# A change to a kernel

A Trainium2 kernel in Tile. Each change is traced through the code before it is run; then its result is given, and at the end why.

## The inputs

From the reference program:

~~~python
D_MODEL = 2048
BATCH = 1
SEQ = 256
DEPTH = 1
DEC_BATCH = 8
DEC_SEQ = 1
PAST_LEN = 256
PAGE_SIZE = 128
N_HEADS = 8
HEAD_DIM = 128
KV_HEADS = 2
HPG = N_HEADS // KV_HEADS
ATTN_DIM = N_HEADS * HEAD_DIM
KV_DIM = KV_HEADS * HEAD_DIM
POOL_DIM = D_MODEL - ATTN_DIM
POOL_WINDOWS = (2, 4, 8, 16)
POOL_GROUPS = len(POOL_WINDOWS)
POOL_GW = POOL_DIM // POOL_GROUPS
POOL_BUF = max(POOL_WINDOWS) - 1
N_BRANCH = 3
PROJ_DIM = ATTN_DIM + 2 * N_BRANCH * KV_DIM + N_BRANCH * N_HEADS + POOL_DIM
ROT_DIM = HEAD_DIM // 4
ROPE_THETA = 500000.0
CMP_LEN = 32
CMP_STRIDE = 16
CMP_HID = HEAD_DIM
SEL_BLOCK = 64
SEL_TOPK = 16
WINDOW = 512
WIN_QBLK = 128
SEL_QBLK = 64
D_FF = 4 * D_MODEL
EPS = 1e-6
SCALE = HEAD_DIM ** -0.5
FORCE_SCORE = 1e4
NEG_INF = -1e30
kernel_name = 'nsa_pool_hybrid_step'
_drawn_inputs = setup_inputs
def setup_inputs(seed: int = 0) -> dict:
    key = jax.random.key(seed)
    ks = jax.random.split(key, 24)
    f32 = jnp.float32
    nrm = lambda k, shape, scale: jax.random.normal(k, shape, f32) * scale
    gain = lambda k: 1.0 + 0.05 * jax.random.normal(k, (DEPTH, D_MODEL), f32)
    n_pages = PAST_LEN // PAGE_SIZE
    n_used = DEC_BATCH * n_pages
    n_phys = n_used + max(1, n_used // 4)
    wb = min(WINDOW, PAST_LEN)
    page_table = jax.random.permutation(ks[5], n_phys)[:n_used].reshape(DEC_BATCH, n_pages).astype(jnp.int32)
    return {
        'x_prompt': nrm(ks[0], (BATCH, SEQ, D_MODEL), 1.0),
        'x_sample': nrm(ks[1], (DEC_BATCH, DEC_SEQ, D_MODEL), 1.0),
        'cache_kv': nrm(ks[2], (DEPTH, n_phys, PAGE_SIZE, 4, KV_HEADS, HEAD_DIM), 1.0),
        'state_win_kv': nrm(ks[3], (DEPTH, DEC_BATCH, wb, 2, KV_HEADS, HEAD_DIM), 1.0),
        'state_pool': nrm(ks[4], (DEPTH, DEC_BATCH, POOL_BUF, POOL_DIM), 1.0),
        'page_table': page_table,
        'norm_mix_pre': gain(ks[6]),
        'w_in': nrm(ks[7], (DEPTH, D_MODEL, PROJ_DIM), D_MODEL ** -0.5),
        'cmp_pos_k': nrm(ks[8], (DEPTH, CMP_LEN, HEAD_DIM), 0.1),
        'cmp_w1_k': nrm(ks[9], (DEPTH, CMP_LEN * HEAD_DIM, CMP_HID), (CMP_LEN * HEAD_DIM) ** -0.5),
        'cmp_w2_k': nrm(ks[10], (DEPTH, CMP_HID, HEAD_DIM), CMP_HID ** -0.5),
        'cmp_pos_v': nrm(ks[11], (DEPTH, CMP_LEN, HEAD_DIM), 0.1),
        'cmp_w1_v': nrm(ks[12], (DEPTH, CMP_LEN * HEAD_DIM, CMP_HID), (CMP_LEN * HEAD_DIM) ** -0.5),
        'cmp_w2_v': nrm(ks[13], (DEPTH, CMP_HID, HEAD_DIM), CMP_HID ** -0.5),
        'pool_w': nrm(ks[14], (DEPTH, POOL_GROUPS, POOL_GW, POOL_GW), POOL_GW ** -0.5),
        'pool_scale': 0.5 + 0.1 * jax.random.normal(ks[15], (DEPTH, POOL_DIM), f32),
        'w_o': nrm(ks[16], (DEPTH, D_MODEL, D_MODEL), D_MODEL ** -0.5),
        'norm_mix_post': gain(ks[17]),
        'norm_mlp_pre': gain(ks[18]),
        'w_up': nrm(ks[19], (DEPTH, D_MODEL, D_FF), D_MODEL ** -0.5),
        'w_down': nrm(ks[20], (DEPTH, D_FF, D_MODEL), D_FF ** -0.5),
        'norm_mlp_post': gain(ks[21]),
    }
def setup_inputs(seed=0):
    import zlib
    import numpy as np
    out = dict(_drawn_inputs(seed))
    spreads = {}
    factors = {'cmp_pos_k': 8.0}
    for name, (base, spread) in spreads.items():
        noise = np.random.default_rng([zlib.crc32(name.encode()), seed]).standard_normal(out[name].shape)
        drawn = base * np.exp(spread * noise) if base else spread * noise
        out[name] = __import__('jax').numpy.asarray(drawn.astype(out[name].dtype))
    for name, factor in factors.items():
        out[name] = (out[name] * factor).astype(out[name].dtype)
    return out
~~~

## The kernel

This version passes the check below. Parts that the changes do not touch are left out, as marked.

~~~python
from contextlib import ExitStack
import numpy as np
import concourse.bass as bass
import concourse.tile as tile
from concourse import mybir
from concourse._compat import with_exitstack
F32 = mybir.dt.float32
F32R = mybir.dt.float32r
I32 = mybir.dt.int32
AF = mybir.ActivationFunctionType
ALU = mybir.AluOpType
AX = mybir.AxisListType
# ... lines 13 to 18 left out
KT = D // 128
# ... lines 20 to 91 left out
def nsa_pool_step(ctx: ExitStack, tc: tile.TileContext, ins, outs):
    nc = tc.nc
    (x_p, x_s, cache, st_win, st_pool, ptab, g_mix_pre, w_in, pos_k, w1_k, w2_k, pos_v, w1_v, w2_v,
# ... lines 95 to 97 left out
    def pool(stack, name, bufs, side="left", **kw):
        return stack.enter_context(tc.tile_pool(name=name, bufs=bufs, side=side, reuse_waits="tile", **kw))
    PS = bass.MemoryType.PSUM
    const = pool(ctx, "const", 1)
    big = pool(ctx, "big", 1)
    wp = pool(ctx, "wp", 3)
    ps_main = pool(ctx, "ps_main", 4, space=PS)
# ... lines 105 to 107 left out
        return ps_main.tile([128, 512], F32, name="pm", tag="pm")
# ... lines 109 to 113 left out
    def C(name, rows=128):
        o, w = _OFF[name]
        return cs[:rows, o:o + w]
    ident = C("ident")
    zst, tst, hst, ast, mst = ExitStack(), ExitStack(), ExitStack(), ExitStack(), ExitStack()
    zp = pool(zst, "zp", 1, side="right")
    tp = pool(tst, "tp", 2, side="right")
    hp = pool(hst, "hp", 1, side="right")
    h_hi = hp.tile([128, KT, T], F32R, name="h_hi")
    h_lo = hp.tile([128, KT, T], F32R, name="h_lo")
    xT = big.tile([128, KT, T], F32, name="xT", tag="X")
    allk = list(range(KT))
    plan, raws, halves = [], {}, {}
    done = {"dma": 0, "conv": 0}
    more = {"from": 0, "to": 0}
    def chunk(src, a, b):
        plan.append((src, a, b))
        return len(plan) - 1
    def dma_to(n):
        while done["dma"] < min(n, len(plan)):
            i = done["dma"]
            src, a, b = plan[i]
            raw = wp.tile([128, 2048], F32, name="raw", tag="raw")
            dst = raw[:, :a * b].rearrange("p (a b) -> p a b", a=a)
            if i == 0:
                for h in range(2):
                    s_ = slice(h * (a // 2), (h + 1) * (a // 2))
                    nc.sync.dma_start(dst[:, s_], src[:, s_])
            else:
                nc.sync.dma_start(dst, src)
            raws[i] = raw
            done["dma"] += 1
    def conv_to(h):
        while done["conv"] <= min(h, 2 * len(plan) - 1):
            i, j = divmod(done["conv"], 2)
            dma_to(i + 1)
            _, a, b = plan[i]
            hw = a * b // 2
# ... lines 152 to 159 stand in the diff
            nc.scalar.activation(wh, r, AF.Copy)
            nc.vector.tensor_tensor(wl, r, wh.bitcast(F32), op=ALU.subtract)
            halves[done["conv"]] = (wh.rearrange("p (a b) -> p a b", b=b), wl.rearrange("p (a b) -> p a b", b=b))
            done["conv"] += 1
            if j == 1:
                dma_to(i + 4)
    def mm3(out, wh, wl, xh, xl, first, last):
        nc.tensor.matmul(out, wh, xh, start=first, stop=False)
        nc.tensor.matmul(out, wh, xl, start=False, stop=False)
        nc.tensor.matmul(out, wl, xh, start=False, stop=last)
# ... lines 170 to 176 stand in the diff
            for h in range(2):
                if before:
                    before(2 * ci + h)
                hh = 2 * c + h
                conv_to(hh + 1)
                wh, wl = halves.pop(hh)
                for m in range(4):
                    s = slice(m * 128, (m + 1) * 128)
                    for k in range(2):
# ... lines 186 to 192 stand in the diff
                    yield
    clock = {"now": 0, "n": 0}
    waiting = []
    def later(d, fn):
        waiting.append((clock["now"] + d, clock["n"], fn))
        clock["n"] += 1
    def tick():
        clock["now"] += 1
        due = sorted(w for w in waiting if w[0] <= clock["now"])
        waiting[:] = [w for w in waiting if w[0] > clock["now"]]
        for _, _, fn in due:
            fn()
    def flush():
        while waiting:
            tick()
    def run(main, fill=None, ratio=1.0):
        acc_ = 0.0
        for _ in main:
            tick()
            acc_ += ratio
            while fill is not None and acc_ >= 1.0:
                acc_ -= 1.0
                if next(fill, "end") == "end":
                    fill = None
    def idle(n):
        for _ in range(n):
            yield
    def chain(*gens):
        for g_ in gens:
            yield from g_
# ... lines 223 to 227 left out
        live = {"a": a, "b": b}
# ... lines 229 to 241 left out
    z_kvw = lin_plan(w_in, 0, 2048, allk)
    z_u0 = lin_plan(w_in, 0, 2584, allk)
    cv = [chunk(w1_v[0, c * 2048:(c + 1) * 2048, :].rearrange("(k p) f -> p k f", p=128), 16, 128) for c in range(2)]
    z_u1 = lin_plan(w_in, 0, 3096, allk)
# ... lines 246 to 249 left out
    o_pool = [lin_plan(w_o, 0, 512 * q, list(range(8, 16))) for q in range(4)]
    o_attn = [lin_plan(w_o, 0, 512 * q, list(range(8))) for q in range(4)]
    NFC = DFF // 128 // FFC
    ups, downs = [], []
    for fc in range(NFC):
        ups.append([lin_plan(w_up, 0, fc * FFC * 128 + 512 * q, allk) for q in range(FFC // 4)])
        downs.append([lin_plan(w_down, fc * FFC * 128, 512 * q, list(range(FFC))) for q in range(4)])
    xr = [big.tile([128, 2, 2, 512], F32, name=f"xr{i}", tag=f"C{i}") for i in range(2)]
    xs_rows = tp.tile([128, 128], F32, name="xs_rows", tag="xs_rows", bufs=1)
    g_rows = tp.tile([72, 128], F32, name="g_rows", tag="g_rows", bufs=1)
    x_pieces = x_p[0].rearrange("(i p) (c f) -> p c i f", p=128, f=512)
    def load_x(c):
        nc.sync.dma_start(xr[c // 2][:, c % 2], x_pieces[:, c])
    def g_load(i):
        gv = (g_mix_pre, g_mix_post, g_mlp_pre, g_mlp_post, pool_sc)[i]
        n = 8 if i == 4 else 16
        nc.sync.dma_start(g_rows[16 * i:16 * i + n, :], gv.rearrange("o (k p) -> (o k) p", p=128))
    load_x(0)
    nc.scalar.dma_start(cs[:, :128], cst[:, :128])
    g_load(0)
    nc.scalar.dma_start(xs_rows, x_s.rearrange("b o (c p) -> (b o c) p", p=128))
    dma_to(1)
    load_x(1)
    dma_to(2)
    load_x(2)
    load_x(3)
    dma_to(3)
    for i in range(1, 5):
        g_load(i)
# ... lines 279 to 284 stand in the diff
    nc.vector.memset(warm, 1.0)
    nc.scalar.activation(warm[:, 0:1], warm[:, 1:2], AF.Sqrt)
    ss = const.tile([128, 10], F32, name="ss")
    nc.vector.memset(ss, 0.0)
    gains = const.tile([128, 72], F32, name="gains")
    g1, g2, g3, g4, gsc = (gains[:, 0:16], gains[:, 16:32], gains[:, 32:48], gains[:, 48:64], gains[:, 64:72])
    def gain_columns(a, b):
        pg = pacc("pP")
        nc.tensor.transpose(pg[:, :b], g_rows[:b, :], ident[:b, :b])
        nc.vector.tensor_copy(gains[:, a:b], pg[:, a:b])
    def x_transposes(j):
        px = pmisc()
        for k in range(2):
            for i in range(2):
                kt = 2 * j + k
                c, f = divmod(kt, 4)
                nc.tensor.transpose(px[:, k * 256 + i * 128:k * 256 + (i + 1) * 128],
                                    xr[c // 2][:, c % 2, i, f * 128:(f + 1) * 128], ident)
        nc.vector.tensor_copy(xT[:, 2 * j:2 * j + 2, 0:SEQ], px.rearrange("p (k t) -> p k t", k=2))
    def x_parts(j):
        for k in range(2):
            kt = 2 * j + k
            nc.scalar.activation(h_hi[:, kt, :], xT[:, kt, :], AF.Copy, scale=g1[:, kt:kt + 1])
        for k in range(2):
            kt = 2 * j + k
            nc.vector.scalar_tensor_tensor(h_lo[:, kt, :], xT[:, kt, :], g1[:, kt:kt + 1],
                                           h_hi[:, kt, :].bitcast(F32), op0=ALU.mult, op1=ALU.subtract)
    def x_squares(c):
        for i in range(2):
            src = xr[c // 2][:, c % 2, i, :]
            nc.scalar.activation(src, src, AF.Square, accum_out=ss[:, 4 * i + c:4 * i + c + 1])
# ... lines 316 to 320 left out
    conv_to(0)
    x_parts(0)
    conv_to(1)
# ... lines 324 to 328 left out
    def rstd_of(dst, src, v):
        a, b = v
        nc.vector.tensor_scalar(a, src, 1.0 / D, EPS, op0=ALU.mult, op1=ALU.add)
# ... lines 332 to 337 left out
    def first_norm():
        nc.scalar.activation(xs_rows, xs_rows, AF.Square, accum_out=ss[:, 8:9])
        s2 = tp.tile([128, 3], F32, name="s2t", tag="s2t", bufs=1)
        nc.vector.memset(s2[:, 2:3], 1.0)
        yield
        pr2 = pmisc()
        nc.tensor.matmul(pr2[:8, 0:1], C("tok16"), ss[:, 8:9], start=True, stop=True)
        nc.vector.tensor_reduce(s2[:, 0:2], ss[:, 0:8].rearrange("p (i c) -> p i c", i=2), axis=AX.X, op=ALU.add)
        nc.vector.tensor_copy(s2[:8, 2:3], pr2[:8, 0:1])
        rstd_of(rtok, s2, (rvs[:, 0, 0:3], rvs[:, 1, 0:3]))
        nc.vector.tensor_scalar(nrtok, rtok, -1.0, None, op0=ALU.mult)
        dg = tp.tile([128, T], F32, name="dg", tag="hx", bufs=1)
        for i in range(3):
            w = 128 if i < 2 else NB
            nc.vector.tensor_scalar(dg[:, i * 128:i * 128 + w], ident[:, :w], rtok[:, i:i + 1], None, op0=ALU.mult)
        yield from idle(3)
        pr = pmisc()
        nc.tensor.matmul(pr[:, :T], ones, dg, start=True, stop=True)
        nc.vector.tensor_copy(rB, pr[:, :T])
        gain_columns(16, 72)
        yield
        nc.gpsimd.tensor_tensor(zc[:, 0:2, :], zc[:, 0:2, :], rB[:, None, :].to_broadcast([128, 2, T]), op=ALU.mult)
        nc.gpsimd.tensor_tensor(zc[:, 2:4, :], zc[:, 2:4, :], rB[:, None, :].to_broadcast([128, 2, T]), op=ALU.mult)
        yield
    zq = [zp.tile([128, 4, T], F32, name=f"zq{i}") for i in range(2)]
    zc = zp.tile([128, 4, T], F32, name="zc")
    kx = zp.tile([128, 2, 16 + T], F32, name="kx")
    zvs = zp.tile([128, 2, T], F32, name="zvs")
    zw = zp.tile([128, 4, T], F32, name="zw")
    def z_evac(dst):
        def f(m, ps):
            nc.vector.tensor_tensor(dst(m), ps[:, :T], rB, op=ALU.mult)
        return f
    half_swap = list(range(16, 32)) + list(range(16))
    cosb, sinb = C("cos", 32), C("sin", 32)
    def rope(v):
        sw = tp.tile([128, 2, T], F32, name="sw", tag="sm", bufs=2)[:32]
# ... lines 375 to 382 left out
    def page_rows(dst, b, page, slot):
        nc.sync.dma_start(dst, cache[0, bass.ds(pages[2 * b + page], 1), :, slot].rearrange("o p g d -> p (o g d)"))
    gw = tp.tile([128, KT, 32], F32, name="gw", tag="gw", bufs=1)
    G = const.tile([128, 3, 24], F32, name="G")
    def gates():
        nc.vector.tensor_tensor(gw, gw, g1[:, :, None].to_broadcast([128, KT, 32]), op=ALU.mult)
        pgt = pmisc()
        for i in range(4):
            for j in range(4):
                nc.tensor.matmul(pgt[32 * j:32 * j + 32, :T], gw[:, 4 * i + j, :], xT[:, 4 * i + j, :],
                                 start=i == 0, stop=i == 3)
            if i % 2:
                yield
        gT = tp.tile([128, T], F32, name="gT", tag="sm", bufs=2)
        nc.vector.tensor_copy(gT, pgt[:, :T])
        yield
        for i, (a, n) in enumerate(((0, 128), (128, 128), (256, 8))):
            pz = pmisc()
            nc.tensor.matmul(pz[:n, :24], gT[:, a:a + n], C("sumsel")[:, :24], start=True, stop=True)
            nc.scalar.activation(G[:n, i, :], pz[:n, :24], AF.Exp, scale=nrtok[:n, i:i + 1])
            nc.vector.tensor_scalar(G[:n, i, :], G[:n, i, :], 1.0, None, op0=ALU.add)
            nc.vector.reciprocal(G[:n, i, :], G[:n, i, :])
            yield
    kcS = zp.tile([128, 256], F32, name="kcS")
    vcR = zp.tile([128, 2, 128], F32, name="vcR")
    vcP = zp.tile([16, 2, 128], F32, name="vcP")
    def split(dst_h, dst_l, src):
        nc.scalar.activation(dst_h, src, AF.Copy)
        nc.vector.tensor_tensor(dst_l, src, dst_h.bitcast(F32), op=ALU.subtract)
    def cmp_tiles():
# ... lines 413 to 419 stand in the diff
        def load():
            b = len(loaded)
            if b < NB:
                rows = tp.tile([128, 2, 256], F32, name="rows", tag="s2", bufs=5)
# ... lines 424 to 431 stand in the diff
        pp = pmisc()
        nc.tensor.transpose(pp[:, :32], pe, ident[:32, :32])
        o = [r[:, :, 288:290].rearrange("p r h -> p h r") for r in (Rh, Rl)]
        split(o[0], o[1], pp[:, :32].rearrange("p (h r) -> p h r", h=2))
        yield
        for b in range(NB):
            load()
            rows = loaded[b]
            pp = pmisc()
            for g in range(2):
                for page in range(2):
                    o = g * 256 + page * 128
                    nc.tensor.transpose(pp[:, o:o + 128], rows[:, page, g * 128:(g + 1) * 128], ident)
            o = [r[:, :, 0:256].rearrange("p r (g x) -> p g x r", g=2)[:, :, 16 * b:16 * b + 16, :] for r in (Rh, Rl)]
            split(o[0], o[1], pp.rearrange("p (g x r) -> p g x r", g=2, r=16))
            yield
    def cmp_prompt(Rh, Rl, zt):
        for g in range(2):
            c0 = 256 + 16 * g
            o = [r[:, :, c0:c0 + 16].rearrange("p r c -> p c r") for r in (Rh, Rl)]
            split(o[0], o[1], zc[:, zt + g, 0:SEQ].rearrange("p (c r) -> p c r", r=16))
            yield
    def cmp_hidden(chunks, Rh, Rl, res):
        ph = pacc("pP")
        for c in range(2):
            for h in range(2):
                hh = 2 * chunks[c] + h
                conv_to(hh + 1)
                wh, wl = halves.pop(hh)
                s = slice(c, c + NCOL)
                for k in range(8):
                    i = 8 * h + k
                    mm3(ph[:, :NCOL], wh[:, k, :], wl[:, k, :], Rh[:, i, s], Rl[:, i, s],
                        c == 0 and i == 0, c == 1 and i == 15)
                    if k == 1:
                        conv_to(hh + 2)
# ... lines 468 to 476 stand in the diff
        nc.vector.tensor_copy(pb, ph[:, 288:289])
        nc.vector.tensor_scalar(hx, ph[:, :288], pb, None, op0=ALU.add)
        k0 = -2.0 * (2.0 / np.pi) ** 0.5
        nc.gpsimd.tensor_tensor(hu, hx, hx, op=ALU.mult)
# ... lines 481 to 493 stand in the diff
            nc.vector.tensor_copy(kcS, po[:, :256])
            nc.vector.tensor_copy(kx[:, :, 0:16], po[:, 256:288].rearrange("p (g c) -> p g c", g=2))
            yield
        else:
            for i in range(2):
                nc.tensor.matmul(po[:, i * 128:(i + 1) * 128], hx[:, i * 128:(i + 1) * 128], w2s,
                                 start=True, stop=True)
            nc.vector.tensor_copy(vcR, po[:, :256].rearrange("p (a d) -> p a d", a=2))
            yield
            po = pmisc()
            for i in range(2):
                nc.tensor.matmul(po[:16, i * 128:(i + 1) * 128], hx[:, 256 + 16 * i:272 + 16 * i], w2s,
                                 start=True, stop=True)
            nc.vector.tensor_copy(vcP, po[:16, :256].rearrange("p (a d) -> p a d", a=2))
            yield
    vrows = zp.tile([128, 2, 4, 128], F32, name="vrows")
    vnew = zp.tile([8, 4, 128], F32, name="vnew")
    def v_rows():
        tiles = [zvs[:, 0, :], zvs[:, 1, :], zw[:, 2, :], zw[:, 3, :]]
        for i in range(3):
            n, s = (128, slice(i * 128, (i + 1) * 128)) if i < 2 else (8, slice(SEQ, T))
            pp = pmisc()
            for m in range(4):
                nc.tensor.transpose(pp[:n, m * 128:(m + 1) * 128], tiles[m][:, s], ident)
            dst = vrows[:, i] if i < 2 else vnew
            nc.vector.tensor_copy(dst, pp[:n].rearrange("p (a d) -> p a d", a=4))
            if i < 2:
                nc.gpsimd.dma_start(kv_p[0, 0, s, 3], dst[:, 0:2, :])
                nc.gpsimd.dma_start(win_p[0, 0, s, 1], dst[:, 2:4, :])
# ... lines 523 to 526 left out
    def k_rows(stage):
        for which in range(2):
            if which == 0:
                tiles = [zc[:, m, :] for m in range(4)]
            else:
                tiles = [kx[:, 0, 16:], kx[:, 1, 16:], zw[:, 0, :], zw[:, 1, :]]
            for i in range(3):
                n, s = (128, slice(i * 128, (i + 1) * 128)) if i < 2 else (8, slice(SEQ, T))
                pp = pmisc()
                for m in range(4):
                    nc.tensor.transpose(pp[:n, m * 128:(m + 1) * 128], tiles[m][:, s], ident)
# ... lines 538 to 556 left out
    sp = tp.tile([128, 1024], F32, name="sp", tag="sp", bufs=1)
    dpart = {}
    def pool_diff(u, q):
        for cc in range(2):
            c = 2 * q + cc
            w = POOLW[c]
            uu = u[:, 2 * cc:2 * cc + 2, :]
            cur, sh = uu, 1
            while sh < w:
                nxt = tp.tile([128, 2, 272], F32, name="nxt", tag="sm", bufs=2)
                lo = 2 * sh - 1
                nc.gpsimd.tensor_tensor(nxt[:, :, lo:272], cur[:, :, lo:272], cur[:, :, lo - sh:272 - sh], op=ALU.add)
                cur = nxt
                sh *= 2
            yield
            pu = pmisc()
            for k in range(2):
                nc.tensor.matmul(pu[:, k * 8:(k + 1) * 8], sp[:120, (2 * c + k) * 128:(2 * c + k + 1) * 128],
                                 C("pw", 120)[:, c * 8:(c + 1) * 8], start=True, stop=True)
            d = tp.tile([128, 2, T], F32, name="d", tag="d", bufs=1)
            nc.vector.scalar_tensor_tensor(d[:, :, SEQ:T], uu[:, :, 272:272 + NB], 1.0 / w - 1.0,
                                           pu[:, :16].rearrange("p (k b) -> p k b", k=2), op0=ALU.mult, op1=ALU.add)
            yield
            nc.vector.scalar_tensor_tensor(d[:, :, 0:SEQ], cur[:, :, 16:272], 1.0 / w, uu[:, :, 16:272],
                                           op0=ALU.mult, op1=ALU.subtract)
            nc.vector.tensor_tensor(d[:, :, 0:16], cur[:, :, 16:32],
                                    C("inv")[:, None, 16 * c:16 * c + 16].to_broadcast([128, 2, 16]), op=ALU.mult)
            nc.vector.tensor_tensor(d[:, :, 0:16], d[:, :, 0:16], uu[:, :, 16:32], op=ALU.subtract)
            dh = tp.tile([128, 2, T], F32R, name="dh", tag="s2", bufs=5)
            dl = tp.tile([128, 2, T], F32R, name="dl", tag="s2", bufs=5)
            split(dh, dl, d)
            dpart[c] = (dh, dl)
            yield
        pp = pmisc()
        for m in range(4):
            nc.tensor.transpose(pp[:23, m * 128:(m + 1) * 128], u[:, m, 16 + 241:16 + T], ident)
        so = tp.tile([128, 512], F32, name="so", tag="d", bufs=1)[:23]
        nc.vector.tensor_copy(so, pp[:23])
        nc.gpsimd.dma_start(pool_p[0, 0, :, q * 512:(q + 1) * 512], so[0:15])
        nc.gpsimd.dma_start(pool_s[0, :, 14, q * 512:(q + 1) * 512], so[15:23])
        yield
    def pool_map(ch, q):
        for cc in range(2):
            c = 2 * q + cc
            hh = 2 * ch + cc
            conv_to(hh + 1)
            wh, wl = halves.pop(hh)
            dh, dl = dpart[c]
            for e in range(2):
                ps = pmain()
                for k in range(2):
                    s = slice(e * 128, (e + 1) * 128)
                    mm3(ps[:, :T], wh[:, k, s], wl[:, k, s], dh[:, k, :], dl[:, k, :], k == 0, k == 1)
                j = 2 * c + e
                def evac(j=j, ps=ps):
                    nc.scalar.activation(cc_hi[:, 8 + j, :], ps[:, :T], AF.Copy, scale=gsc[:, j:j + 1])
                    nc.vector.scalar_tensor_tensor(cc_lo[:, 8 + j, :], ps[:, :T], gsc[:, j:j + 1],
                                                   cc_hi[:, 8 + j, :].bitcast(F32), op0=ALU.mult, op1=ALU.subtract)
                later(1, evac)
                if e == 0:
                    conv_to(hh + 2)
                yield
    def scores(g, i, st):
        w = 128 * (i + 1)
        qs = slice(i * 128, (i + 1) * 128)
        mask = C("mk1") if i else C("mk0")
# ... lines 623 to 636 left out
        for e, kmat, width, mk in ((eS, kx[:, g, 0:16 + w], 16 + w, mask), (None, zw[:, g, 0:w], w, mask[:, 16:])):
# ... lines 638 to 658 left out
        yield from idle(3 if i else 1)
# ... lines 660 to 666 left out
        yield from idle(2)
    def values(g, i, st):
# ... lines 669 to 694 left out
        split(cc_hi[:, 4 * g:4 * g + 4, qs], cc_lo[:, 4 * g:4 * g + 4, qs], o)
        yield
    def prompt_attn():
        prev = None
        for g in range(2):
            for i in range(2):
                st = {}
                a = scores(g, i, st)
                if prev is None:
                    yield from a
                else:
                    yield from merge(a, prev, 14 if i else 10, 10 if not i else 6)
                prev = values(g, i, st)
        yield from prev
    def sample_attn():
# ... lines 710 to 735 left out
        nc.tensor.matmul(pw_[:, :24], C("ohb", 8), G[:8, 2, :], start=True, stop=True)
        gr = ap.tile([128, 2, 24], F32, name="gr", tag="gr", bufs=1)
        nc.vector.tensor_tensor(gr[:, 0, :], pw_[:, :24], C("gsel"), op=ALU.mult)
        nc.vector.tensor_tensor(gr[:, 1, :], pw_[:, :24], C("gselc"), op=ALU.mult)
# ... lines 740 to 755 left out
        nc.vector.tensor_tensor(ec, pS[:64, :256], C("c64", 64), op=ALU.add)
        yield
        yield from soft(ec, 64, 2)
# ... lines 759 to 799 left out
        for br in range(2):
            for g in range(2):
                p0 = 32 * (2 * br + g)
                nc.tensor.matmul(pN[p0:p0 + 32, 0:8], qs[:, 32 * g:32 * g + 32],
                                 zw[:, g, SEQ:T] if br else kx[:, g, 16 + SEQ:], start=True, stop=True)
        es = ap.tile([128, T], F32, name="es_s", tag="es_s", bufs=1)
        nc.scalar.activation(es[:, 0:256], pS[:, 0:256], AF.Copy)
        nc.vector.tensor_tensor(es[:, 256:T], pN[:, 0:8], C("smask"), op=ALU.add)
        yield
        yield from soft(es, 128, 0)
        yield from idle(2)
# ... lines 811 to 841 left out
        pf = pmisc()
        nc.tensor.matmul(pf[:, :64], o1, C("sel1"), start=True, stop=False)
        nc.tensor.matmul(pf[:, :64], oc, C("sel2", 64), start=False, stop=True)
        split(cc_hi[:, 0:8, SEQ:T], cc_lo[:, 0:8, SEQ:T], pf[:, :64].rearrange("p (h b) -> p h b", h=8))
        yield
    u = [None, None]
    def u_tile(q):
        def f(m):
            if m == 0:
                u[q] = tp.tile([128, 4, 16 + T], F32, name="u", tag="u", bufs=1)
                nc.gpsimd.memset(u[q][:, :, 0:16], 0.0)
            return u[q][:, m, 16:16 + T]
        return f
    def z_first(h):
        if h + 2 < KT // 2:
            x_transposes(h + 2)
            x_parts(h + 2)
        if h in (2, 4, 6, 7):
            x_squares((h - 1) // 2)
    def start_loads():
        load_pages()
        nc.gpsimd.memset(gw, 0.0)
        nc.sync.dma_start(gw[:, :, 0:24], w_in[0, :, 2560:2584].rearrange("(k p) f -> p k f", p=128))
        nc.sync.dma_start(sp[:120], st_pool.rearrange("o b j c -> (o b j) c"))
        yield
    def raw_evac(m, ps):
        nc.vector.tensor_copy(zc[:, m, :], ps[:, :T])
    def rope_quantum(v):
        rope(v)
# ... lines 871 to 885 stand in the diff
    drain(fill)
    res = []
# ... lines 888 to 895 stand in the diff
    run(linear(z_q0, h_hi, h_lo, z_evac(lambda m: zq[0][:, m, :])), fill, 0.5)
    drain(fill)
    rope(zq[0][:32, 0:2, :])
    rope(zq[0][:32, 2:4, :])
    run(pool_map(p_1, 1))
    run(linear(z_q1, h_hi, h_lo, z_evac(lambda m: zq[1][:, m, :])))
    rope(zq[1][:32, 0:2, :])
    rope(zq[1][:32, 2:4, :])
    hst.close()
    tst.close()
    mp = pool(ctx, "mp", 1)
    ap = pool(ast, "ap", 2, side="right")
    mT = mp.tile([128, KT, T], F32, name="mT", tag="M")
    qm = ap.tile([128, 2, 288], F32, name="qm", tag="qm", bufs=1)
    nc.gpsimd.memset(qm, 0.0)
    ptm = ap.tile([128, 4, 288], F32, name="ptm", tag="ptm", bufs=1)
    nc.gpsimd.memset(ptm, 0.0)
    def o_first(q):
        def f(m, ps):
            nc.scalar.activation(mT[:, 4 * q + m, :], ps[:, :T], AF.Copy)
        return f
    fill = merge(prompt_attn(), chain(idle(10), sample_attn()), 80, 56)
    run(chain(*[linear(o_pool[q], cc_hi, cc_lo, o_first(q)) for q in range(4)]), fill, 2.3)
    drain(fill)
    nc.scalar.activation(warm[:, 0:1], warm[:, 1:2], AF.Sqrt)
    ast.close()
    tq = pool(ctx, "tq", 3)
    h2p = pool(ctx, "h2p", 1)
    h2h = h2p.tile([128, KT, T], F32R, name="h2h")
    h2l = h2p.tile([128, KT, T], F32R, name="h2l")
    def new_acc(tag):
        a = tq.tile([128, T], F32, name="acc", tag=tag, bufs=1)
        nc.gpsimd.memset(a, 0.0)
        return a
    def square(src):
        sq = tq.tile([128, T], F32, name="sq", tag="sq", bufs=4)
        nc.scalar.activation(sq, src, AF.Square)
        return sq
    def accumulate(a, sq):
# ... lines 935 to 941 stand in the diff
            nc.vector.tensor_tensor(mT[:, j, :], mT[:, j, :], ps[:, :T], op=ALU.add)
            def sq():
                t_ = square(mT[:, j, :])
                if j < KT - 3:
                    later(1, lambda: accumulate(acc0, t_))
                else:
                    last["sq"].append(t_)
            later(1, sq)
        return f
    def feature_norm(parts, b1, b2):
        for i, a in enumerate((0, 128, T - 128)):
            for k, p in enumerate(parts):
                nc.tensor.matmul(b1[:, i:i + 1], p[:, a:a + 128], ones[:, 0:1], start=k == 0, stop=k == len(parts) - 1)
        r = tq.tile([128, 3], F32, name="r", tag="r3")
        rstd_of(r, b1[:, 0:3], (rvs[:, 0, 0:3], rvs[:, 1, 0:3]))
        dg = tq.tile([128, T], F32, name="t_", tag="t_")
        for i in range(3):
            w = 128 if i < 2 else NB
            nc.vector.tensor_scalar(dg[:, i * 128:i * 128 + w], ident[:, 128 - w:], r[:, i:i + 1], None, op0=ALU.mult)
# ... lines 961 to 984 stand in the diff
        if s < KT:
            t_ = tq.tile([128, T], F32, name="t_", tag="t_")
            nc.vector.scalar_tensor_tensor(t_, mT[:, s, :], g2[:, s:s + 1], rB2, op0=ALU.mult, op1=ALU.mult)
            eng = nc.vector if s < 2 or s % 2 else nc.gpsimd
            eng.tensor_tensor(xT[:, s, :], xT[:, s, :], t_, op=ALU.add)
        k = s - 1
        if 0 <= k < KT:
            nc.scalar.activation(h2h[:, k, :], xT[:, k, :], AF.Copy, scale=g3[:, k:k + 1])
            steps[k] = square(xT[:, k, :])
        k = s - 2
        if 0 <= k < KT:
            nc.vector.scalar_tensor_tensor(h2l[:, k, :], xT[:, k, :], g3[:, k:k + 1],
                                           h2h[:, k, :].bitcast(F32), op0=ALU.mult, op1=ALU.subtract)
            accumulate(acc1, steps.pop(k))
    m2 = mp.tile([128, KT, T], F32, name="m2", tag="M")
    rB3 = const.tile([128, T], F32, name="rB3", tag="rB")
    def h2_before(j):
        if j == 0:
            for s_ in range(6):
                h2_step(s_)
        for s_ in (2 * j + 6, 2 * j + 7):
            h2_step(s_)
    def second_norm():
        p2 = pacc("pP")
        yield from feature_norm((acc1,), pacc("pS"), p2)
        nc.vector.tensor_copy(rB3, p2[:, :T])
# ... lines 1011 to 1017 stand in the diff
        for kt in range(0, KT, 2):
            pp = pmisc()
            for k in range(2):
                for i in range(2):
                    nc.tensor.transpose(pp[:, i * 256 + k * 128:i * 256 + (k + 1) * 128],
                                        xT[:, kt + k, i * 128:(i + 1) * 128], ident)
            nc.vector.tensor_copy(rows["y"][:, :, kt * 128:(kt + 2) * 128], pp.rearrange("p (i c) -> p i c", i=2))
            yield
    def shift_rows():
        n = 255 * 512 // 16
        for b in range(NB):
            o = [bass.AP(tensor=t.tensor, offset=t.offset + (b * 256 + r0) * 512, ap=[[n, 16], [1, n]])
                 for t, r0 in ((win_s, 0), (st_win, 1))]
            nc.gpsimd.dma_start(o[0], o[1])
            yield
        nc.gpsimd.dma_start(pool_s[0, :, 0:14, :].rearrange("b j c -> b (j c)"),
                            st_pool[0, :, 1:15, :].rearrange("b j c -> b (j c)"))
        yield
    acc2 = None
    todo = []
    LAST = NFC - 1
    def out_rows():
        while True:
            if todo:
                j = todo.pop(0)
                pp = pmisc()
                for i in range(2):
                    nc.tensor.transpose(pp[:, i * 128:(i + 1) * 128], m2[:, j, i * 128:(i + 1) * 128], ident)
                nc.scalar.activation(rows["o"][:, :, j * 128:(j + 1) * 128],
                                     pp[:, :256].rearrange("p (i c) -> p i c", i=2), AF.Copy)
            yield
    for fc in range(NFC):
        ah = big.tile([128, FFC, T], F32R, name="ah", tag="C0")
        al = big.tile([128, FFC, T], F32R, name="al", tag="C1")
        def a_evac(q):
            def f(m, ps):
                j = 4 * q + m
                t_ = tq.tile([128, T], F32, name="t_", tag="t_")
                nc.vector.scalar_tensor_tensor(t_, ps[:, :T], 0.0, rB3, op0=ALU.max, op1=ALU.mult)
                def parts():
                    sq = square(t_)
# ... lines 1059 to 1063 left out
        fill = None
        for q in range(FFC // 4):
            first = fc == 0 and q == 0
            if first:
                fill = chain(idle(25), second_norm())
            if fc == 0 and q == 1:
                fill = y_rows()
            if fc == 1 and q == 0:
                fill = shift_rows()
            run(linear(ups[fc][q], h2h, h2l, a_evac(q), before=h2_before if first else None), fill,
# ... lines 1074 to 1077 left out
        def d_evac(q):
            def f(m, ps):
# ... lines 1080 to 1084 left out
                if fc == LAST:
                    def sq():
                        t_ = square(m2[:, j, :])
                        if j < KT - 3:
                            later(1, lambda: accumulate(acc2, t_))
                        else:
                            last["sq"].append(t_)
# ... lines 1092 to 1098 left out
        for q in range(4):
            run(linear(downs[fc][q], ah, al, d_evac(q)), rows_fill if fc == LAST else fill, 0.3)
# ... lines 1101 to 1116 left out
    tt = tq.tile([128, 128], F32, name="tt", tag="t_")
# ... lines 1118 to 1139 left out
def kernel(**inputs):
    import concourse.bacc as _bacc
    from concourse.bass_utils import run_bass_kernel_spmd as _run
# ... lines 1143 to 1156 left out
~~~

## The check

Each version is built for the chip and then run in the instruction-level simulator with its race detector on. The run must end, and the outputs must be finite and agree with the reference within bounds. A version can fail by a data race, a semaphore race, a deadlock, NaN or inf, wrong values, a read of memory that it has not written, or a refusal by the build. The simulator fills memory that was never written with NaN and refuses most reads of bytes that still belong to an earlier tile. Tile gives a tile its slot at its first write; tiles of one tag take their slots in the order in which the code first writes them, while other ready work may be reordered; a deadlock over slots is found when the kernel is built. The race detector takes semaphore waits and drains, with what follows from them, as order. Queue order serves between TensorE's matmuls and transposes, except in the row-tile case below; on another engine it does not order a compute instruction's write after an earlier compute instruction's read, whatever the distance. It also counts as data races, when nothing orders them, two engines on one PSUM bank and 32-partition quadrant, reads included; two matmuls from different row tiles of one tiling mode into one bank and quadrant; and two Pool instructions in which different Q7 cores both read or both write the same 16 partitions, the cores being counted from each operand's start partition. A wait on an engine's compute instruction covers its earlier compute instructions. Most reads of SBUF or PSUM bytes last written under another tensor's name are refused, padding included.

## Change 1, to the kernel above

~~~diff
--- before.py
+++ after.py
@@ -152,8 +152,9 @@
             r = raws[i][:, j * hw:(j + 1) * hw]
             h_ = done["conv"]
             if more["from"] <= h_ < more["to"]:
-                wh = more["pool"].tile([128, 1024], F32R, name="wh", tag=f"wh{h_}")[:, :hw]
-                wl = more["pool"].tile([128, 1024], F32R, name="wl", tag=f"wl{h_}")[:, :hw]
+                t_ = more["tiles"][(h_ - more["from"]) // 2]
+                o = 2048 * ((h_ - more["from"]) % 2)
+                wh, wl = t_[:, o:o + hw], t_[:, o + 1024:o + 1024 + hw]
             else:
                 wh = wp.tile([128, 1024], F32R, name="wh", tag="wh")[:, :hw]
                 wl = wp.tile([128, 1024], F32R, name="wl", tag="wl")[:, :hw]
@@ -170,7 +171,7 @@
     def lin_plan(w, row0, col0, order):
         return [(chunk(w[0, row0 + k * 128:row0 + k * 128 + 512, col0:col0 + 512].rearrange("(k p) f -> p k f", p=128),
                        4, 512), k) for k in order[::4]]
-    def linear(chunks, xh, xl, evac, before=None):
+    def linear(chunks, xh, xl, evac, before=None, ahead=True):
         ps = [pmain() for _ in range(4)]
         n = len(chunks)
         for ci, (c, k0) in enumerate(chunks):
@@ -186,7 +187,7 @@
                         kk = k0 + 2 * h + k
                         mm3(ps[m][:, :T], wh[:, k, s], wl[:, k, s], xh[:, kk, :], xl[:, kk, :],
                             ci == 0 and h == 0 and k == 0, ci == n - 1 and h == 1 and k == 1)
-                    if m == 0:
+                    if m == 0 and (ahead or ci < n - 1 or h == 0):
                         conv_to(hh + 2)
                     if ci == n - 1 and h == 1:
                         evac(m, ps[m])
@@ -279,6 +280,10 @@
     pt_i = const.tile([1, 16], I32, name="pt_i")
     nc.sync.dma_start(pt_i, ptab.rearrange("b n -> (b n)")[None, :])
     nc.sync.dma_start(cs[:, 128:], cst[:, 128:])
+    pes = [tp.tile([32, 128], F32, name=f"pe{i}", bufs=1) for i in range(2)]
+    w2t = [tp.tile([128, 128], F32, name=f"w2t{i}", bufs=1) for i in range(2)]
+    for t_, src in ((pes[0], pos_k), (pes[1], pos_v), (w2t[0], w2_k), (w2t[1], w2_v)):
+        nc.sync.dma_start(t_, src[0])
     ones = const.tile([128, 128], F32, name="ones")
     nc.vector.memset(ones, 1.0)
     warm = const.tile([1, 2], F32, name="warm")
@@ -413,7 +418,7 @@
         Rh = big.tile([128, 16, RC], F32R, name="Rh", tag="C0")
         Rl = big.tile([128, 16, RC], F32R, name="Rl", tag="C1")
         return Rh, Rl
-    def cmp_rows(slot, pos_e, Rh, Rl):
+    def cmp_rows(slot, pe, Rh, Rl):
         nc.gpsimd.memset(Rh[:, :, NCOL:RC].bitcast(F32), 0.0)
         nc.gpsimd.memset(Rl[:, :, NCOL:RC].bitcast(F32), 0.0)
         loaded = []
@@ -424,8 +429,6 @@
                 for page in range(2):
                     page_rows(rows[:, page, :], b, page, slot)
                 loaded.append(rows)
-        pe = tp.tile([32, 128], F32, name="pe", tag="pe", bufs=1)
-        nc.sync.dma_start(pe, pos_e[0])
         for _ in range(4):
             load()
         yield from idle(6)
@@ -468,9 +471,7 @@
                     if k % 2:
                         yield
         res.append(ph)
-    def cmp_out(slot, w2, ph):
-        w2s = tp.tile([128, 128], F32, name="w2s", tag="w2s", bufs=1)
-        nc.sync.dma_start(w2s, w2[0])
+    def cmp_out(slot, w2s, ph):
         hx = tp.tile([128, 288], F32, name="hx", tag="hx", bufs=1)
         hu = tp.tile([128, 288], F32, name="hu", tag="hu", bufs=1)
         pb = tp.tile([128, 1], F32, name="pb", tag="pb", bufs=1)
@@ -481,13 +482,13 @@
         nc.gpsimd.tensor_scalar(hu, hu, 0.044715 * k0, k0, op0=ALU.mult, op1=ALU.add)
         nc.gpsimd.tensor_tensor(hu, hu, hx, op=ALU.mult)
         nc.gpsimd.tensor_scalar(hu, hu, 80.0, None, op0=ALU.min)
-        yield from idle(4)
+        yield from idle(5)
         nc.scalar.activation(hu, hu, AF.Exp)
-        yield
+        yield from idle(2)
         nc.vector.tensor_scalar(hu, hu, 1.0, None, op0=ALU.add)
         nc.vector.reciprocal(hu, hu)
         nc.vector.tensor_tensor(hx, hx, hu, op=ALU.mult)
-        yield from idle(2)
+        yield from idle(5)
         po = pmisc()
         if slot == 0:
             nc.tensor.matmul(po[:, :288], w2s, hx, start=True, stop=True)
@@ -871,15 +872,15 @@
         yield
     run(linear(z_kvc, h_hi, h_lo, raw_evac, before=z_first), chain(idle(20), start_loads()), 1.0)
     R = cmp_tiles()
-    fill = chain(first_norm(), rope_quantum(zc[:32, 0:2, :]), cmp_rows(0, pos_k, *R), cmp_prompt(*R, 0))
+    fill = chain(first_norm(), rope_quantum(zc[:32, 0:2, :]), cmp_rows(0, pes[0], *R), cmp_prompt(*R, 0))
     run(linear(z_kvs, h_hi, h_lo, z_evac(lambda m: kx[:, m, 16:] if m < 2 else zvs[:, m - 2, :])), fill, 0.95)
     drain(fill)
     rope(kx[:32, :, 16:])
     res = []
     run(cmp_hidden(ck, *R, res))
     R = cmp_tiles()
-    fill = chain(cmp_out(0, w2_k, res[0]), cmp_rows(1, pos_v, *R), cmp_prompt(*R, 2), gates())
-    run(linear(z_kvw, h_hi, h_lo, z_evac(lambda m: zw[:, m, :])), fill, 0.6)
+    fill = chain(cmp_out(0, w2t[0], res[0]), cmp_rows(1, pes[1], *R), cmp_prompt(*R, 2), gates())
+    run(linear(z_kvw, h_hi, h_lo, z_evac(lambda m: zw[:, m, :])), fill, 0.75)
     rope(zw[:32, 0:2, :])
     fill = chain(fill, v_rows())
     run(linear(z_u0, h_hi, h_lo, z_evac(u_tile(0))), fill, 0.6)
@@ -888,8 +889,8 @@
     run(cmp_hidden(cv, *R, res))
     cc_hi = big.tile([128, KT, T], F32R, name="cc_hi", tag="C0")
     cc_lo = big.tile([128, KT, T], F32R, name="cc_lo", tag="C1")
-    fill = chain(cmp_out(1, w2_v, res[0]), pool_diff(u[0], 0))
-    run(linear(z_u1, h_hi, h_lo, z_evac(u_tile(1))), fill, 0.7)
+    fill = chain(cmp_out(1, w2t[1], res[0]), pool_diff(u[0], 0))
+    run(linear(z_u1, h_hi, h_lo, z_evac(u_tile(1))), fill, 0.85)
     drain(fill)
     run(pool_map(p_0, 0))
     fill = chain(idle(2), pool_diff(u[1], 1))
@@ -935,7 +936,6 @@
         nc.gpsimd.tensor_tensor(a, a, sq, op=ALU.add)
     acc0, acc1 = new_acc("acc0"), new_acc("acc1")
     last = {"sq": []}
-    xst = ExitStack()
     def o_evac(q):
         def f(m, ps):
             j = 4 * q + m
@@ -961,24 +961,25 @@
         yield
         nc.tensor.matmul(b2[:, :T], ones, dg, start=True, stop=True)
         yield
-    run(chain(*[linear(o_attn[q], cc_hi, cc_lo, o_evac(q)) for q in range(4)]))
+    run(chain(*[linear(o_attn[q], cc_hi, cc_lo, o_evac(q), ahead=q < 3) for q in range(4)]))
+    more["from"] = 2 * ups[0][0][0][0] + 3
+    more["to"] = more["from"] + 4
+    more["tiles"] = [big.tile([128, 4096], F32R, name=f"xc{i}", tag=f"C{i}") for i in range(2)]
     fill = k_rows(lambda: tq.tile([128, 2, T], F32, name="so", tag="so").rearrange("p a b -> p (a b)")[:, :512])
     next(fill)
     tick()
     next(fill)
     flush()
+    conv_to(more["from"])
     pr2 = pacc("pP")
     norm = feature_norm((acc0, *last["sq"]), pacc("pS"), pr2)
     next(norm)
     next(fill)
     next(fill)
+    conv_to(more["from"] + 2)
     drain(norm)
     drain(fill)
     zst.close()
-    more["pool"] = pool(xst, "xc", 1, side="right")
-    more["from"] = 2 * ups[0][0][0][0] + 3
-    more["to"] = more["from"] + 3
-    conv_to(more["to"] - 1)
     rB2 = pr2[:, :T]
     steps = {}
     def h2_step(s):
@@ -1011,7 +1012,6 @@
         yield
     rows = {}
     def y_rows():
-        xst.close()
         yp = pool(ctx, "yp", 1, side="right")
         rows["y"] = yp.tile([128, 2, D], F32, name="yrow")
         rows["o"] = yp.tile([128, 2, D], F32, name="orow")
~~~

### Trace

1. Hunks in order.
- `conv_to`: extra halves become slices of `more["tiles"]` (tags C0, C1 of `big`) instead of tiles in pool `xc`.
- `linear`: new flag `ahead`, which gates `conv_to(hh + 2)`.
- Setup: new `pes` [32,128] x2 and `w2t` [128,128] x2 in `tp`, `bufs=1`, no tag, four Sync DMAs.
- `cmp_rows`: takes `pe`; local tile and DMA removed.
- `cmp_out`: takes `w2s`; local tile and DMA removed; idles 4→5, 1→2, 2→5.
- Call sites: new arguments; ratios 0.6→0.75 and 0.7→0.85.
- `xst` removed.
- `o_attn`: `ahead=q < 3`; range of 4 halves; `xc0`, `xc1` [128,4096] F32R; the one `conv_to` call after `zst.close()` replaced by two in the norm section.
- `y_rows`: `xst.close()` removed.

2. Do `pes[0]` and `pes[1]` share one slot? If they did, the DMA into `pes[1]` would wait on Sync for the transpose of `pes[0]`. That transpose comes after `z_kvc`, whose weights load behind it on Sync, which would be a slot deadlock. The default tag is the variable name, and here each tile gets an explicit name: `pe0`, `pe1`, `w2t0`, `w2t1`. `zq = [zp.tile(..., name=f"zq{i}") ...]` has the same form in a `bufs=1` pool, and both tiles are read in attention after both are written. So the name separates the slots, and each of the four tiles has its own.

3. Writers before readers: `dma_start(t_, src[0])` fills all 32x128 of each `pe` and all 128x128 of each `w2t`, fp32 to fp32 on Sync with no cast. Readers are `transpose(pp[:, :32], pe, ...)` and the `w2s` matmuls, all before `tst.close()`. Pairing is k with slot 0 and v with slot 1. `tp` grows by one `pe` and one `w2s`, 512 + 512 bytes per partition. The total cannot be formed from the printed lines.

4. Half indices. Let U = 2*`ups[0][0][0][0]`. `o_attn[q]` has `order[::4]` = [0, 4], so n = 2, and U directly follows the last half of `o_attn[3]`, U-1.
- q=3, ci=1, h=0: hh=U-2, `conv_to(U-1)`, and at m=0 `h == 0` holds, so `conv_to(U)`.
- h=1: hh=U-1, `conv_to(U)` is already done; the gate is false, so U+1 is not converted.
- from = U+3, to = U+7.
- `conv_to(U+3)` converts U+1 and U+2 into `wp`, and U+3 into `xc0`. `conv_to(U+5)` converts U+4 and U+5.
- Tags `wh`/`wl` have 3 slots: U, U+1, U+2 are live, and U+1 and U+2 wait only on the matmuls of U-2 and U-1, traced earlier. No fourth slot is asked for until U+7.

5. Offsets, with hw = 4*512/2 = 1024.
- U+3: `xc0`, wh 0:1024, wl 1024:2048. U+4: `xc0`, o=2048, wh 2048:3072, wl 3072:4096.
- U+5 and U+6: the same two ranges in `xc1`.
- The top index is 4096, the tile width. Each slice is written whole by the ACT Copy or the DVE subtract before `halves.pop`, with F32R output as in the `wp` branch. `rearrange(b=512)` gives [128,2,512].

6. Tag size: `xc` is 4096*4 = 16384 bytes. NCOL is at least 290 (`288:290`), with RC above `c + NCOL`, so `Rh` is at least 16*290*4 = 18560 bytes. C0 and C1 do not grow, and the old `xc` pool of 6x4096 bytes is gone.

7. Order on C0 and C1 (one slot each). Does `xc0` take C0 while `cc_hi` is still read? The last readers of `cc_hi`/`cc_lo` are the `mm3` calls of `o_attn[3]`, all traced before the first write of `xc0` in `conv_to(more["from"])`. This is what the gate secures as well: nothing at or past U+3 is converted inside that linear. The ACT write waits on those matmuls, whose weights U-1 were converted earlier on ACT and DVE, so no cycle forms. Tile also orders that write after the release.

8. Next tenants: `ah` (C0) and `al` (C1). The tile() calls come before the `ups` linear, but the slot is taken at first write, inside `parts()` from `a_evac`. The body of `parts` is left out. `evac` runs only at ci = n-1 = 3, h = 1, which is hh = U+7. The linear consumes U to U+7 in order; `xc0` is last read at U+4 and `xc1` at U+6. `xc1`'s second half is written at hh=U+4, m=0 by `conv_to(U+6)`. Every access to `xc0` and `xc1` precedes the first possible write of `ah`/`al`. U+7 is converted at hh=U+5 into the `wp` slot freed by U.

9. Raw slots, 3 on tag `raw`; chunk A = U/2. Converting U+1 (j=1) calls `dma_to(A+4)`, loading up to A+3 into A's slot after both halves of A are read. U+3 finishes A+1 and loads A+4; U+5 finishes A+2 and loads A+5. Each DMA waits on conversions traced before it, and those do not depend on later Sync work.

10. Neighbours of the moved conversions. They now sit between `k_rows` steps and `feature_norm`, and touch SBUF only, so no PSUM bank is added. `rB2 = pr2[:, :T]` stays as it was. With `xst` gone, `zst.close()` leaves the right side empty until `yp` opens in `y_rows`; reuse of those bytes is covered by `reuse_waits="tile"`. No reference to `xst` or `more["pool"]` is left in the printed lines.

11. Ratios and idles. `cmp_out` gains 1+1+3 = 5 quanta. A linear of 4 chunks has 8 halves; `yield` sits per m, so 32 quanta. `z_kvw` gives 32*0.75 = 24 fill steps against 19, and `z_u1` gives 27 against 22: exactly 5 more each. So the fill ends each linear at the same point as before.
- Is `kx[:, :, 0:16]` or `zw` read early? `v_rows` is chained behind the fill into the `z_u0` run, after `zw` is evacuated, and reads `zvs` and `zw[:, 2:4]`.
- Tag `u` has one slot: does the `u[1]` write precede the last read of `u[0]`? Evacuation starts at quantum 29 (last half). By quantum 28 the fill has made floor(28*0.85) = 23 steps, against floor(28*0.7) = 19 before, a net shift of 23-5 = 18 against 19. `cmp_out(1)` now takes 5+2+5+2 = 14 printed yields, plus `pool_diff` 3+3+1 = 7, total 21. The last `u[0]` read, the transposes, is traced in step 21, at quantum 25, ahead of the memset of `u[1]` at quantum 29.
- `pP`: `ph` is read in the first fill step, before `gates` or the next `pacc("pP")`.

12. Removed DMAs: the old `pe` and `w2s` reloads carried slot-reuse waits on their own tags, which no longer exist.

13. Weighing. No step reached a fault. The riskiest new access is the ACT write into `xc0` over `cc_hi`, closed by `conv_to(more["from"])` standing after the `o_attn` run, and on the far side by `if ci == n - 1 and h == 1: evac(m, ps[m])` placing `ah`/`al` after U+6. The residual risks are the 1 KiB growth of `tp` and the tag default of step 2. A pass is expected.

Verdict before the run: it passes the check (chance of passing: 80 in 100).

### Result

The version passed the check.

## Why change 1 passed

A near version deadlocked:

~~~text
DeadlockException: Deadlock detected!
Tile u_2159 (needed by I-2160, InstMemset from kernel.py::853) is waiting for a slot of tag 'u' (without tag= or offset=, a tile's tag is its name) of pool 'tp' (bufs=1); all of that tag's slots are held by u_1725.
Tile pm_2199 (needed by I-2200, InstMatmult from kernel.py::168) is waiting for a slot of tag 'pm' (without tag= or offset=, a tile's tag is its name) of pool 'ps_main' (bufs=4); all of that tag's slots are held by pm_1897, pm_1898, pm_1899, pm_1900.
[cut]
~~~

From that version to this one:

~~~diff
--- before.py
+++ after.py
@@ -881,5 +881,5 @@
     R = cmp_tiles()
     fill = chain(cmp_out(0, w2t[0], res[0]), cmp_rows(1, pes[1], *R), cmp_prompt(*R, 2), gates())
-    run(linear(z_kvw, h_hi, h_lo, z_evac(lambda m: zw[:, m, :])), fill, 0.6)
+    run(linear(z_kvw, h_hi, h_lo, z_evac(lambda m: zw[:, m, :])), fill, 0.75)
     rope(zw[:32, 0:2, :])
     fill = chain(fill, v_rows())
@@ -891,5 +891,5 @@
     cc_lo = big.tile([128, KT, T], F32R, name="cc_lo", tag="C1")
     fill = chain(cmp_out(1, w2t[1], res[0]), pool_diff(u[0], 0))
-    run(linear(z_u1, h_hi, h_lo, z_evac(u_tile(1))), fill, 0.7)
+    run(linear(z_u1, h_hi, h_lo, z_evac(u_tile(1))), fill, 0.85)
     drain(fill)
     run(pool_map(p_0, 0))
~~~

The tightest place is the single slot of tag `u` (`tag="u", bufs=1`). `nc.gpsimd.memset(u[q][:, :, 0:16], 0.0)` for `u[1]` is traced at the first evacuation of `z_u1`. It takes the slot only once `u[0]` is released, so all reads of `u[0]` should be traced before it.

The change lengthens `cmp_out` by 5 quanta: slot 1 now yields 5+2+5+2 = 14 times. `pool_diff` adds 3+3+1, so the transposes that last read `u[0]` are fill step 21. With one yield per `m` there are 32 quanta, and the memset is traced inside quantum 29, after 28 rounds of fill.

At 0.85 that gives floor(23.8) = 23 steps, and step 21 lands at quantum 25. At 0.7 it gives floor(19.6) = 19: steps 20 and 21, the `d[:, :, 0:SEQ]` reads of `uu` and the transposes, fall behind the memset and the evacuation that writes `u[1]`.

The message shows this: `u_2159` waits at the memset for the slot held by `u_1725`. `pm_2199` waits on four `pm` tiles, likely the `z_u1` accumulators whose evacuation needs `u[1]`. The rule comes from the code's `bufs=1` and the message; the full cycle is cut off. The base kernel was safe at 0.7 because it needed only 9+7 = 16 steps. The line that keeps it right is `fill, 0.85`. The other line that differs, `fill, 0.75`, feeds a fill that is drained after the `z_u0` run, so it does not move this count.

On a chip. No chip run of this version is shown, and a pass in the simulator leaves that open.

The trace in hindsight. Step 11 decided it: 14+7 = 21 steps, reached at quantum 25, ahead of the memset in quantum 29; the numbers recount correctly. Its remarks "a net shift of 23-5 = 18 against 19" and "the same point as before" are true, the first at quantum 28 and the second at the end of the linear; the margin before the memset fell from 19-16 = 3 steps to 23-21 = 2. The totals 24/19 and 27/22 are right.

The message settles step 2: without `tag=` or `offset=`, a tile's tag is its name. The pass settles the growth of `tp` in step 3. Step 8 rested on the left-out body of `parts`, step 6 on inferred `NCOL` and `RC`. Step 7 wrongly credits the `ahead` gate with keeping U+3 out of the `o_attn` linear: without the gate the last call there is `conv_to(hh + 2)` at hh = U-1, which reaches only U+1. Step 13 named `xc0` as riskiest; the near version broke at tag `u`.

To carry over. When idles are added to a generator interleaved by ratio with a main loop, recount the step at which the last read of each one-slot tile is traced, and check that it still precedes the first write of the next tile of that tag.
